# A change to a kernel

A Trainium2 kernel in Tile for eight cores. Each change is traced through the code before it is run; then its result is given, and at the end why.

## The inputs

From the reference program:

~~~python
D_MODEL = 1024
BATCH = 1
SEQ = 256
DEPTH = 2
CHUNK = 64
Q_BLOCK = 128
NORM_EPS = 1e-6
D_RNN = D_MODEL
LRU_BLOCKS = 16
LRU_BLOCK_DIM = D_RNN // LRU_BLOCKS
CONV_WIDTH = 4
LRU_C = 8.0
DIFF_HEADS = 8
DIFF_HEAD_DIM = D_MODEL // DIFF_HEADS // 2
DIFF_WIDTH = DIFF_HEADS * 2 * DIFF_HEAD_DIM
SWA_Q_HEADS = 16
SWA_KV_HEADS = 2
SWA_HEAD_DIM = 64
SWA_GROUP = SWA_Q_HEADS // SWA_KV_HEADS
WINDOW = 128
WINDOW_CHUNKS = WINDOW // CHUNK
REL_BUCKETS = 32
REL_MAX_DISTANCE = 1024
N_ATTN_HEADS = DIFF_HEADS + SWA_Q_HEADS
N_BRANCHES = 3
PEER_HEADS = 8
PEER_N_KEYS = 128
PEER_N_EXPERTS = PEER_N_KEYS * PEER_N_KEYS
PEER_TOPK = 16
PEER_D_KEY = 256
PEER_HALF = PEER_D_KEY // 2
PEER_BLOCK = 128
SPLITS = (D_RNN, D_RNN, DIFF_WIDTH, DIFF_WIDTH, DIFF_WIDTH,
          SWA_Q_HEADS * SWA_HEAD_DIM, SWA_KV_HEADS * SWA_HEAD_DIM, SWA_KV_HEADS * SWA_HEAD_DIM)
D_IN_PROJ = sum(SPLITS)
kernel_name = "hybrid_lru_diffattn_swa_peer_block"
~~~

The reference program's inputs, by name, type and shape, before any split over the cores:

~~~text
x: bfloat16 [1, 256, 1024]
rel_bias: bfloat16 [32, 24]
final_norm_g: bfloat16 [1024]
norm_mix_g: bfloat16 [2, 1024]
w_in: bfloat16 [2, 1024, 6400]
conv_w: bfloat16 [2, 4, 1024]
conv_b: bfloat16 [2, 1024]
lru_wx: bfloat16 [2, 16, 64, 64]
lru_bx: bfloat16 [2, 16, 64]
lru_wa: bfloat16 [2, 16, 64, 64]
lru_ba: bfloat16 [2, 16, 64]
lru_a_param: bfloat16 [2, 1024]
diff_lambda: bfloat16 [2, 4, 64]
diff_subln_g: bfloat16 [2, 128]
swa_sinks: bfloat16 [2, 16]
w_gate: bfloat16 [2, 1024, 3072]
b_gate: bfloat16 [2, 3072]
w_branch: bfloat16 [2, 3, 1024, 1024]
w_out: bfloat16 [2, 1024, 1024]
norm_ffn_g: bfloat16 [2, 1024]
peer_wq: bfloat16 [2, 1024, 2048]
peer_subkeys: bfloat16 [2, 8, 2, 128, 128]
peer_u: bfloat16 [2, 16384, 1024]
peer_v: bfloat16 [2, 16384, 1024]
~~~

## The kernel

This version passes the check below.

~~~python
import math
import numpy as np
import concourse.bass as bass
import concourse.masks as masks
from concourse import mybir
from concourse.kernels.custom_comms import mesh
ALL = ("core_a", "core_b", "hbm")
GROUPS = [list(range(8))]
BF = mybir.dt.bfloat16
HF = mybir.dt.float16
F32 = mybir.dt.float32
U32 = mybir.dt.uint32
ACTF = mybir.ActivationFunctionType
OP = mybir.AluOpType
AX = mybir.AxisListType
P = 128
D = 1024
NT = 256
TL = 32
DEPTH = 2
EPS = 1e-6
NEG = -1.0e30
def input_shard_spec():
    return {
        "x": (None, ALL, None),
        "w_branch": (None, None, None, ALL),
        "w_out": (None, ALL, None),
        "peer_wq": (None, None, ALL),
        "peer_subkeys": (None, ALL, None, None, None),
        "peer_u": (None, ALL, None),
        "peer_v": (None, ALL, None),
        "conv_w": (None, None, ALL),
        "conv_b": (None, ALL),
        "lru_wx": (None, ALL, None, None),
        "lru_wa": (None, ALL, None, None),
        "lru_bx": (None, ALL, None),
        "lru_ba": (None, ALL, None),
        "lru_a_param": (None, ALL),
        "swa_sinks": (None, ALL),
    }
def _buckets():
    rel = np.arange(-255, 257)
    n = np.abs(rel)
    nf = np.maximum(n, 1).astype(np.float32)
    large = 8 + (np.log(nf / np.float32(8)) / np.float32(math.log(1024 / 8)) * np.float32(8)).astype(np.int32)
    large = np.minimum(large, 15)
    b = np.where(rel > 0, 16, 0) + np.where(n < 8, n, large)
    oh = np.zeros((32, 512), np.float32)
    oh[b, np.arange(512)] = 1.0
    return np.ascontiguousarray(oh[:, :384])
def kernel(tc, ins, outs):
    nc = tc.nc
    out = outs[0]
    V, S, G, T = nc.vector, nc.scalar, nc.gpsimd, nc.tensor
    pid = nc.sync.partition_id()
    bfnp = mybir.dt.np(BF)
    oh_dram = nc.inline_tensor(_buckets().astype(bfnp), name="rel_onehot")
    skew = nc.dram_tensor("bias_skew", [3, P, 384], BF)
    import contextlib
    with contextlib.ExitStack() as st:
        cst = st.enter_context(tc.sbuf_pool(name="cst", bufs=1))
        wp = st.enter_context(tc.sbuf_pool(name="wp", bufs=1))
        up = st.enter_context(tc.sbuf_pool(name="up", bufs=8))
        xp = st.enter_context(tc.sbuf_pool(name="xp", bufs=1))
        ac = st.enter_context(tc.sbuf_pool(name="ac", bufs=1))
        sm = st.enter_context(tc.sbuf_pool(name="sm", bufs=2))
        ps = st.enter_context(tc.psum_pool(name="ps", bufs=4))
        pt = st.enter_context(tc.psum_pool(name="pt", bufs=1))
        bk = st.enter_context(tc.psum_pool(name="bk", bufs=3))
        x_own = ac.tile([TL, D], BF, name="x_own", tag="big1")
        Y = nc.sync
        Y.dma_start(out=x_own[:], in_=ins["x"][0])
        rowsn = cst.tile([16, P], BF, name="rowsn")
        rowsf = cst.tile([24, P], BF, name="rowsf")
        rows = cst.tile([24, P], BF, name="rows")
        tab = cst.tile([32, 3], BF, name="tab")
        oh = ac.tile([32, 384], BF, name="oh", tag="hh")
        lap = cst.tile([P, DEPTH], BF, name="lap")
        S.dma_start(out=rowsn[0:16, :], in_=ins["norm_mix_g"].rearrange("l (k p) -> (l k) p", p=P))
        apid = nc.scalar.partition_id()
        S.dma_start(out=tab[:, 0:1], in_=ins["rel_bias"][:, bass.ds(apid, 1)], allow_slow_non_contiguous=True)
        S.dma_start(out=tab[:, 1:3], in_=ins["rel_bias"][:, bass.ds(apid * 2 + 8, 2)], allow_slow_non_contiguous=True)
        S.dma_start(out=oh[:], in_=oh_dram[:])
        lamb = ac.tile([P, DEPTH, 4, 64], BF, name="lamb", tag="big2")
        sinkb = cst.tile([P, DEPTH, 2], BF, name="sinkb")
        wlru = ac.tile([P, 2, DEPTH, 64], BF, name="wlru", tag="gb")
        def small_loads(part):
            if part == 0:
                Y.dma_start(out=rowsf[0:16, :], in_=ins["norm_ffn_g"].rearrange("l (k p) -> (l k) p", p=P))
                Y.dma_start(out=rowsf[16:24, :], in_=ins["final_norm_g"].rearrange("(k p) -> k p", p=P))
                Y.dma_start(out=lap[:], in_=ins["lru_a_param"].rearrange("l p -> p l"), allow_slow_non_contiguous=True)
                Y.dma_start(out=rows[0:8, :], in_=ins["conv_w"].rearrange("l j p -> (l j) p"))
                Y.dma_start(out=rows[8:10, :], in_=ins["conv_b"][:, :])
                Y.dma_start(out=rows[10:12, :], in_=ins["lru_bx"].rearrange("l n j -> l (n j)"))
                Y.dma_start(out=rows[12:14, :], in_=ins["lru_ba"].rearrange("l n j -> l (n j)"))
                Y.dma_start(out=rows[14:16, :], in_=ins["diff_subln_g"][:, :])
                for l in range(DEPTH):
                    Y.dma_start(out=rows[16 + 3 * l:19 + 3 * l, :],
                                in_=ins["b_gate"][l].rearrange("(n c) -> n c", n=3)[:, bass.ds(pid * 128, 128)])
            else:
                Y.dma_start(out=wlru[:, 0], in_=ins["lru_wx"].rearrange("l n i j -> (n i) l j"))
                Y.dma_start(out=wlru[:, 1], in_=ins["lru_wa"].rearrange("l n i j -> (n i) l j"))
                Y.dma_start(out=lamb[:], in_=ins["diff_lambda"][:].rearrange("l a d -> (l a d)").partition_broadcast(P))
                Y.dma_start(out=sinkb[:], in_=ins["swa_sinks"][:].rearrange("l h -> (l h)").partition_broadcast(P))
        W = {}
        chains = {}
        def load(depth, out, in_, behind=None, key="w"):
            chain = chains.setdefault(key, [])
            d = nc.sync.dma_start(out=out, in_=in_)
            i = d.ins
            names = [chain[-depth]] if len(chain) >= depth else []
            if behind is not None:
                names.append(behind.ins.name)
            for n in names:
                tc.add_manual_dep(i, n, mybir.DependencyInfo(mybir.DependencyClass.Sync, mybir.DependencyReason.DATA))
            chain.append(i.name)
            return d
        def load_in(l, behind=None):
            w = W[l] = {}
            win = wp.tile([P, 8, 1024], BF, name="win")
            src = ins["w_in"][l].rearrange("(k p) n -> p k n", p=P)
            kv = pid // 4
            for slot, base in [(0, 0), (2, 2048), (3, 3072)]:
                if l == 0 and slot == 3:
                    small_loads(0)
                load(4 if l == 0 else 3, win[:, :, slot * 128:(slot + 1) * 128], src[:, :, bass.ds(pid * 128 + base, 128)], behind)
            if l == 0:
                small_loads(1)
            load(3, win[:, :, 640:768], src[:, :, bass.ds(pid * 128 + 5120, 128)], behind)
            for slot, base in [(12, 6144), (14, 6272)]:
                load(3, win[:, :, slot * 64:(slot + 1) * 64], src[:, :, bass.ds(kv * 64 + base, 64)], behind)
            for slot, base in [(1, 1024), (4, 4096)]:
                load(3, win[:, :, slot * 128:(slot + 1) * 128], src[:, :, bass.ds(pid * 128 + base, 128)], behind)
            w["win"] = win
        def load_mid(l, behind=None):
            w = W[l]
            wg = wp.tile([P, 8, 3, 128], BF, name="wg")
            gsrc = ins["w_gate"][l].rearrange("(k p) n -> p k n", p=P)
            for n in range(3):
                w["first"] = load(3, wg[:, :, n, :], gsrc[:, :, bass.ds(pid * 128 + n * 1024, 128)], behind)
            w["wg"] = wg
            if l == 0:
                load_u(0, 0, 4, w["first"])
            wb = wp.tile([P, 3, 8, 128], BF, name="wb")
            for n in (2, 1, 0):
                load(3, wb[:, n, :, :], ins["w_branch"][l, n].rearrange("(p r) d -> p r d", p=P), behind)
            w["wb"] = wb
            if l:
                load_late(l, behind)
        def load_late(l, behind=None):
            w = W[l]
            if l == 0:
                load_u(0, 4, 8, behind)
            wo = wp.tile([P, 8, 128], BF, name="wo")
            load(3, wo[:], ins["w_out"][l].rearrange("p (k m) -> p k m", k=8), behind)
            w["wo"] = wo
            wq = wp.tile([P, 8, 256], BF, name="wq")
            for z in range(2):
                load(3, wq[:, 4 * z:4 * z + 4], ins["peer_wq"][l, 512 * z:512 * z + 512].rearrange("(k p) n -> p k n", p=P), behind)
            w["wq"] = wq
            sk = wp.tile([P, 2, 128], BF, name="sk")
            w["last"] = load(3, sk[:], ins["peer_subkeys"][l, 0].rearrange("c k d -> k c d"), behind)
            w["sk"] = sk
            if l == 0:
                load_u(0, 8, 16, behind)
        def load_u(l, lo, hi, behind=None):
            W[l].setdefault("un", [])
            for j in range(lo, hi):
                un = up.tile([P, D], BF, name="un")
                W[l]["un_last"] = load(2, un[:], ins["peer_u"][l, j * 128:(j + 1) * 128], behind, "u")
                W[l]["un"].append(un)
        def load_v(l, behind=None):
            vt = wp.tile([P, 16, D], BF, name="vt")
            for j in range(16):
                load(4, vt[:, j, :], ins["peer_v"][l, j * 128:(j + 1) * 128], behind, "v")
            W[l]["v"] = vt
        load_in(0)
        load_mid(0)
        S.preload_act_table_set("sqrt_and_others")
        ident = cst.tile([P, P], BF, name="ident")
        masks.make_identity(nc, ident[:])
        ones = cst.tile([P, P], BF, name="ones")
        V.memset(ones[:], 1.0 / 1024.0)
        iota_i = ac.tile([P, P], mybir.dt.int32, name="iota_i", tag="g2")
        G.iota(iota_i[:], pattern=[[1, P]], base=0, channel_multiplier=0)
        cand = []
        for h in range(2):
            cd = cst.tile([P, P], F32, name=f"cand{h}")
            G.memset(cd[:], NEG)
            cand.append(cd)
        eps = cst.tile([P, 1], F32, name="eps")
        V.memset(eps[:], EPS)
        expo = cst.tile([P, 2], F32, name="expo")
        V.memset(expo[:, 0:1], -0.5)
        V.memset(expo[:, 1:2], 0.5)
        gains = cst.tile([P, 40], F32, name="gains")
        prow = pt.tile([P, 16], BF, name="prow", tag="pt")
        T.transpose(prow[:], rowsn[0:16, :], ident[0:16, 0:16])
        V.tensor_copy(gains[:, 0:16], prow[:])
        gmix, gffn, gfin = gains[:, 0:16], gains[:, 16:32], gains[:, 32:40]
        xT = xp.tile([P, 8, TL], F32, name="xT0")
        px = bk.tile([P, 8, TL], BF, name="px", tag="bk")
        for k in range(8):
            T.transpose(px[:, k, :], x_own[:, k * 128:(k + 1) * 128], ident[0:TL, 0:TL])
        V.tensor_copy(xT[:], px[:])
        normed = []
        def squares_of(xT, by_token):
            sq = ac.tile([P, 8, TL], BF, name="sq")
            for z in range(2):
                part = (slice(None), slice(None), slice(16 * z, 16 * z + 16)) if by_token else (slice(None), slice(4 * z, 4 * z + 4))
                V.tensor_tensor(sq[part], xT[part], xT[part], OP.mult)
            return sq
        def norm(xT, g, dst, table, by_token):
            sq = squares_of(xT, by_token)
            xg = ac.tile([P, 8, TL], F32, name="xg")
            G.tensor_tensor(xg[:], xT[:], g.unsqueeze(2).broadcast_to([P, 8, TL]), OP.mult)
            pn = ps.tile([P, TL], F32, name="pn", tag="ps")
            for k in range(8):
                end = T.matmul(pn[:], ones[:], sq[:, k, :], start=(k == 0), stop=(k == 7))
            rs = sm.tile([P, TL], F32, name="rs")
            root = S.activation(rs[:], pn[:], ACTF.Sqrt, bias=eps[:])
            with tc.issue_after(root.ins):
                S.preload_act_table_set(table)
            V.reciprocal(rs[:], rs[:])
            done = V.tensor_tensor(dst, xg[:], rs[:].unsqueeze(1).broadcast_to([P, 8, TL]), OP.mult)
            normed.extend([end.ins, root.ins, done.ins])
            return sq, end
        def allgather(dst, src, pat="R p f -> S p R f", stream=None, sizes=None):
            mesh.tile_mesh_allgather_device(tc, dst, src, pat, sizes, replica_groups=GROUPS, stream=stream)
        def alltoall(dst, src, pat=None, stream=None):
            mesh.tile_mesh_alltoall_device(tc, dst, src, pat, replica_groups=GROUPS, stream=stream)
        def busy(n, lhs, rhs):
            wm = pt.tile([P, 256], F32, name="wm", tag="pt")
            for _ in range(n):
                T.matmul(wm[:], lhs, rhs, start=True, stop=True)
        def gather_norm(xT, g, fill=None):
            hT = ac.tile([P, 256], HF, name="hT")
            sq, end = norm(xT, g, hT[:].rearrange("p (k t) -> p k t", k=8), "natural_log_exp_and_others" if fill is None else "exp_and_others" if fill[1] == 4 else "gelu_apprx_tanh_and_others", fill is not None and fill[1] == 4)
            if fill is None:
                W["sq"] = sq[:]
            else:
                W[fill[0]]["mark"] = end.ins
                turn(*fill)
                busy(4, ones[:], sq[:])
            hA = ac.tile([P, 8, 256], HF, name="hA")
            allgather(hA[:], hT[:])
            return hA[:].rearrange("p r (k t) -> p r k t", k=8)
        def send_half(z, psend):
            pr = ac.tile([P, 8, P], HF, name=f"pr{z}")
            alltoall(pr[:], psend[:], stream=f"p{z}")
            return pr
        def add_half(pr, dst, src):
            pp = ps.tile([P, P], F32, name="pp", tag="ps")
            for r in range(8):
                T.matmul(pp[:], identh[:], pr[:, r, :], start=(r == 0), stop=(r == 7))
            V.tensor_tensor(dst, pp[:].rearrange("p (k t) -> p k t", k=dst.shape[1]), src, OP.add)
        hA0 = gather_norm(xT, gmix[:, 0:8])
        ab = cst.tile([P, DEPTH], F32, name="ab")
        with tc.issue_after(normed[1]):
            S.activation(ab[:], lap[:], ACTF.Abs)
        with tc.issue_after(normed[1]):
            S.activation(ab[:], ab[:], ACTF.Exp, scale=-1.0)
        with tc.issue_after(normed[1]):
            logged = S.activation(ab[:], ab[:], ACTF.Ln, bias=1.0)
        identh = cst.tile([P, P], HF, name="identh")
        with tc.issue_after(normed[2]):
            V.tensor_copy(identh[:], ident[:])
        ioe = cst.tile([P, P, 8], HF, name="ioe")
        with tc.issue_after(normed[2]):
            V.tensor_copy(ioe[:], iota_i[:].unsqueeze(2).broadcast_to([P, P, 8]))
        io16 = cst.tile([P, 16, 16], HF, name="io16")
        with tc.issue_after(normed[2]):
            V.tensor_copy(io16[:], iota_i[:, 0:16].unsqueeze(2).broadcast_to([P, 16, 16]))
        ls4 = cst.tile([P, DEPTH], F32, name="ls4")
        with tc.issue_after(normed[2]):
            V.tensor_scalar(ls4[:], lap[:], -1.0, 0.0, OP.mult, OP.max)
        V.tensor_tensor(ls4[:], ls4[:], ab[:], OP.add)
        V.tensor_scalar(ls4[:], ls4[:], -4.0, None, OP.mult)
        with tc.issue_after(logged.ins):
            S.preload_act_table_set("exp_and_others")
        bias = cst.tile([P, 3, 257], BF, name="bias")
        brep = ac.tile([P, 3, 384], BF, name="brep", tag="big0")
        for h in range(3):
            pb = ps.tile([P, 384], F32, name="pb", tag="ps")
            with tc.issue_after(normed[0]):
                pbs = T.matmul(pb[:], tab[:, h:h + 1].broadcast_to([32, P]), oh[:], start=True, stop=True)
            (V.tensor_copy if h == 1 else S.copy)(brep[:, h, :], pb[:])
        G.dma_start(out=skew[:].rearrange("h p f -> p h f"), in_=brep[:])
        base = skew[0].flatten()
        src = bass.AP(tensor=base.tensor, offset=127, ap=[[383, P], [P * 384, 3], [1, 256]])
        G.dma_start(out=bias[:, :, 0:256], in_=src)
        G.memset(bias[0:64, :, 192:256], NEG)
        G.memset(bias[64:128, 1:3, 64:128], NEG)
        with tc.issue_after(pbs.ins):
            busy(10, ones[:], W["sq"])
        prow3 = bk.tile([P, 24], BF, name="prow3", tag="bk")
        with tc.issue_after(pbs.ins):
            T.transpose(prow3[:], rowsf[:], ident[0:24, 0:24])
        V.tensor_copy(gains[:, 16:40], prow3[:])
        prow2 = bk.tile([P, 22], BF, name="prow2", tag="bk")
        with tc.issue_after(pbs.ins):
            T.transpose(prow2[:], rows[0:22, :], ident[0:22, 0:22])
        cols = cst.tile([P, 24], F32, name="cols")
        V.tensor_copy(cols[:, 0:22], prow2[:])
        convw, convb = cols[:, 0:8], cols[:, 8:10]
        lbx, lba, subg = cols[:, 10:12], cols[:, 12:14], cols[:, 14:16]
        bg = cst.tile([P, DEPTH, 3], F32, name="bg")
        V.tensor_scalar(bg[:], cols[:, 16:22].rearrange("p (l n) -> p l n", l=DEPTH), 0.5, None, OP.mult)
        hbx = cst.tile([P, DEPTH], F32, name="hbx")
        V.tensor_scalar(hbx[:], lbx, 0.5, None, OP.mult)
        hba = cst.tile([P, DEPTH], F32, name="hba")
        V.tensor_scalar(hba[:], lba, 0.5, None, OP.mult)
        convd = cst.tile([P, DEPTH * 4, P], BF, name="convd")
        for j in range(DEPTH * 4):
            V.tensor_scalar(convd[:, j, :], ident[:], convw[:, j:j + 1], None, OP.mult)
        wxa = []
        for l in range(DEPTH):
            t = cst.tile([P, 2, P], BF, name=f"wxa{l}")
            V.memset(t[:], 0.0)
            for g in range(2):
                for b in range(2):
                    V.tensor_copy(t[b * 64:(b + 1) * 64, g, b * 64:(b + 1) * 64], wlru[b * 64:(b + 1) * 64, g, l, :])
            wxa.append(t)
        lpr = ac.tile([P, DEPTH, 2, 64], F32, name="lpr", tag="precv")
        V.tensor_tensor(lpr[:], lamb[:, :, 0:4:2, :], lamb[:, :, 1:4:2, :], OP.mult)
        lsum = cst.tile([P, DEPTH, 2], F32, name="lsum")
        V.tensor_reduce(lsum[:], lpr[:], AX.X, OP.add)
        S.activation(lsum[:], lsum[:], ACTF.Exp)
        lam = cst.tile([P, DEPTH], F32, name="lam")
        V.tensor_tensor(lam[:], lsum[:, :, 0], lsum[:, :, 1], OP.subtract)
        sg = cst.tile([P, DEPTH], F32, name="sg")
        for l in range(DEPTH):
            li = 0.8 - 0.6 * math.exp(-0.3 * l)
            V.tensor_scalar(lam[:, l:l + 1], lam[:, l:l + 1], li, None, OP.add)
            V.tensor_scalar(sg[:, l:l + 1], subg[:, l:l + 1], 1.0 - li, None, OP.mult)
        kz = cst.tile([P, 2, 256], HF, name="kz")
        skz = cst.tile([P, 2, 256], HF, name="skz")
        G.memset(kz[:], 0.0)
        G.memset(skz[:], 0.0)
        def prepare(l):
            w = W[l]
            w["uT"] = wp.tile([P, 8, 2048], BF, name="uT", tag="uT")
        def turn(l, lo, hi, quiet=False):
            w = W[l]
            for e in range(lo, hi):
                un = w["un"][e]
                pu = bk.tile([P, 8, P], BF, name="pu_t", tag="bk")
                with tc.issue_after(w["mark"]):
                    for k in range(8):
                        w["turned"] = T.transpose(pu[:, k, :], un[:, k * 128:(k + 1) * 128], ident[:])
                for q in range(2):
                    dst, src = w["uT"][:, 4 * q:4 * q + 4, e * 128:(e + 1) * 128], pu[:, 4 * q:4 * q + 4, :]
                    if q and not quiet:
                        V.tensor_copy(dst, src)
                    else:
                        S.copy(dst, src)
        def mixing(l, hA, xT):
            w = W[l]
            win = w["win"]
            def projT(dst, slot):
                for k in range(8):
                    T.matmul(dst, win[:, k, slot * 128:(slot + 1) * 128], hA[:, :, k, :], start=(k == 0), stop=(k == 7))
            G.tensor_copy(bias[:, 1:3, 256:257], sinkb[:, l, :].unsqueeze(2))
            def attend(kind, qq, kk):
                probs = []
                w_ = 257 if kind == "s" else 256
                pr2 = ac.tile([P, 2, 2, w_], HF, name=f"pr_{kind}", tag="oh0" if kind == "d" else "oh1")
                at2 = ac.tile([P, 2, 1 if kind == "d" else 2, 256], HF, name=f"at_{kind}", tag="oh2" if kind == "s" else "at_d")
                for qb in (1, 0):
                    if kind == "d":
                        k0, nk, b0, extra = 0, (256 if qb else 128), (0 if qb else 128), 0
                    else:
                        k0, nk, b0, extra = (64 if qb else 0), (192 if qb else 128), (64 if qb else 128), 1
                    pscore = ps.tile([P, 2, nk + extra], F32, name=f"psc_{kind}{qb}", tag="ps")
                    bsrc = bias[:, 0:1, b0:b0 + nk].broadcast_to([P, 2, nk]) if kind == "d" else bias[:, 1:3, b0:b0 + nk + extra]
                    T.matmul(pscore[:], ident[:], bsrc, start=True, stop=False)
                    T.matmul(pscore[:, :, 0:nk], qq[:, qb * 128:(qb + 1) * 128], kk[:, :, k0:k0 + nk], start=False, stop=True)
                    mx = sm.tile([P, 2], F32, name=f"mx_{kind}{qb}")
                    V.tensor_reduce(mx[:], pscore[:], AX.X, OP.max, negate=True)
                    pr = pr2[:, qb]
                    zz = sm.tile([P, 2], F32, name=f"zz_{kind}{qb}")
                    if kind == "s" and qb:
                        G.memset(pr[:, :, 0:64], 0.0)
                    for a in range(2):
                        S.activation(pr[:, a, k0:k0 + nk + extra], pscore[:, a, :], ACTF.Exp, bias=mx[:, a:a + 1],
                                     accum_out=zz[:, a:a + 1])
                    rz = sm.tile([P, 2], F32, name=f"rz_{kind}{qb}")
                    V.reciprocal(rz[:], zz[:])
                    span = 256 if qb else 128
                    if kind == "d":
                        V.tensor_tensor(rz[:, 1:2], rz[:, 1:2], lam[:, l:l + 1], OP.mult)
                        V.tensor_scalar(pr[:, 1, 0:span], pr[:, 1, 0:span], rz[:, 1:2], None, OP.mult)
                        at = at2[:, qb]
                        V.scalar_tensor_tensor(at[:, 0, 0:span], pr[:, 0, 0:span], rz[:, 0:1], pr[:, 1, 0:span], OP.mult, OP.subtract)
                    else:
                        at = at2[:, qb]
                        for a in range(2):
                            V.tensor_scalar(at[:, a, 0:span], pr[:, a, 0:span], rz[:, a:a + 1], None, OP.mult)
                    probs.append(at)
                return probs
            hC = ac.tile([P, 8, 256], HF, name="hC", tag="precv")
            arrived = V.tensor_copy(hC[:].rearrange("p k (r t) -> p k r t", r=8), hA.rearrange("p r k t -> p k r t"))
            for slot in (12, 14):
                with tc.issue_after(arrived.ins):
                    V.tensor_copy(win[:, :, slot * 64 + 64:slot * 64 + 128], win[:, :, slot * 64:slot * 64 + 64])
            px = bk.tile([P, 256], F32, name="plx", tag="bk")
            projT(px[:], 0)
            xb = ac.tile([P, 260], HF, name="xb")
            V.memset(xb[:, 0:4], 0.0)
            S.copy(xb[:, 4:260], px[:])
            pq = ps.tile([P, 2, 256], F32, name="pq", tag="ps")
            projT(pq[:, 0, :], 2)
            projT(pq[:, 1, :], 3)
            qT = ac.tile([P, 256], HF, name="qT")
            S.activation(qT[:], pq[:, 0, :], ACTF.Copy, scale=0.125)
            V.tensor_copy(kz[0:64, 0, :], pq[0:64, 1, :])
            V.tensor_copy(kz[64:128, 1, :], pq[64:128, 1, :])
            pc = bk.tile([P, 256], F32, name="pc", tag="bk")
            for j in range(4):
                T.matmul(pc[:], convd[:, l * 4 + j, :], xb[:, 1 + j:257 + j], start=(j == 0), stop=(j == 3))
            xc = ac.tile([P, 256], HF, name="xc")
            S.activation(xc[:], pc[:], ACTF.Identity, bias=convb[:, l:l + 1])
            pq2 = ps.tile([P, 2, 256], F32, name="pq2", tag="ps")
            projT(pq2[:, 0, :], 5)
            projT(pq2[:, 1, :], 6)
            sqT = ac.tile([P, 256], HF, name="sqT")
            S.activation(sqT[:], pq2[:, 0, :], ACTF.Copy, scale=0.125)
            V.tensor_copy(skz[0:64, 0, :], pq2[0:64, 1, :])
            V.tensor_copy(skz[64:128, 1, :], pq2[64:128, 1, :])
            pg = ps.tile([P, 2, 256], F32, name="pg", tag="ps")
            T.matmul(pg[:, 0, :], wxa[l][:, 0, :], xc[:], start=True, stop=True)
            T.matmul(pg[:, 1, :], wxa[l][:, 1, :], xc[:], start=True, stop=True)
            tx = ac.tile([P, 256], F32, name="tx")
            ta = ac.tile([P, 256], F32, name="ta", tag="ta")
            S.activation(ta[:], pg[:, 1, :], ACTF.Tanh, bias=hba[:, l:l + 1], scale=0.5)
            S.activation(tx[:], pg[:, 0, :], ACTF.Tanh, bias=hbx[:, l:l + 1], scale=0.5)
            aatl = ac.tile([P, 2, 256], F32, name="aatl", tag="oh3")
            aa, tl = aatl[:, 0], aatl[:, 1]
            S.activation(aa, ta[:], ACTF.Exp, bias=ls4[:, l:l + 1], scale=ls4[:, l:l + 1])
            S.activation(tl, ta[:], ACTF.Tanh, bias=ls4[:, l:l + 1], scale=ls4[:, l:l + 1])
            G.tensor_scalar(tx[:], tx[:], 1.0, None, OP.add)
            G.tensor_tensor(tx[:], tx[:], xc[:], OP.mult)
            a2 = ac.tile([P, 256], F32, name="a2")
            V.tensor_tensor(a2[:], aa, aa, OP.mult)
            V.scalar_tensor_tensor(a2[:], a2[:], 1.0, tl, OP.add, OP.mult)
            squares = V.tensor_scalar(a2[:], a2[:], -0.25, 0.0, OP.mult, OP.max)
            probs_d = attend("d", qT, kz)
            pgb = bk.tile([P, 256], F32, name="pgb", tag="bk")
            projT(pgb[:], 1)
            gb = ac.tile([P, 256], HF, name="gb")
            S.copy(gb[:], pgb[:])
            gq = ac.tile([P, 256], F32, name="gq", tag="xg")
            G.tensor_tensor(gq[:], gb[:], gb[:], OP.mult)
            G.tensor_scalar(gq[:], gq[:], 0.044715, 1.0, OP.mult, OP.add)
            G.tensor_tensor(gq[:], gq[:], gb[:], OP.mult)
            probs_s = attend("s", sqT, skz)
            if l:
                load_mid(l, arrived)
            wg, wb = w["wg"], w["wb"]
            vv = ac.tile([P, 2, 256], HF, name="vv")
            pv = bk.tile([P, 2, 256], F32, name="pv", tag="bk")
            for tt in range(2):
                for k in range(8):
                    T.matmul(pv[:, tt, 0:128], hC[:, k, tt * 128:(tt + 1) * 128], win[:, k, 512:640], start=(k == 0), stop=(k == 7))
                for k in range(8):
                    T.matmul(pv[:, tt, 128:256], hC[:, k, tt * 128:(tt + 1) * 128], win[:, k, 896:1024], start=(k == 0), stop=(k == 7))
            V.tensor_copy(vv[:, :, 0:128], pv[:, :, 0:128])
            V.tensor_copy(vv[:, :, 128:256], pv[:, :, 128:256])
            if l == 0:
                prepare(0)
            g2 = ac.tile([P, 256], HF, name="g2", tag="g2")
            tanh = S.activation(g2[:], gq[:], ACTF.Tanh, scale=math.sqrt(2.0 / math.pi))
            with tc.issue_after(tanh.ins):
                S.preload_act_table_set("sqrt_and_others")
            G.tensor_scalar(g2[:], g2[:], 0.5, 0.5, OP.mult, OP.add)
            G.tensor_tensor(g2[:], g2[:], gb[:], OP.mult)
            gt, pgts = {}, {}
            def gate(n, after):
                half = pgts.setdefault(n // 2, None)
                if half is None:
                    half = pgts[n // 2] = bk.tile([P, 2, 256], F32, name="pgt", tag="bk")
                for k in range(8):
                  with tc.issue_after(after.ins):
                    w["gate"] = T.matmul(half[:, n % 2, :], wg[:, k, n, :], hA[:, :, k, :], start=(k == 0), stop=(k == 7))
            pT = {}
            def flip(kind, p1, p0):
                nh = 1 if kind == "d" else 2
                ptr = (pt if kind == "d" else bk).tile([P, nh, 384], HF, name=f"ptr_{kind}", tag="pt" if kind == "d" else "bk")
                for a in range(nh):
                    T.transpose(ptr[:, a, 128:256], p1[:, a, 0:128], identh[:])
                    T.transpose(ptr[:, a, 256:384], p1[:, a, 128:256], identh[:])
                    w["flip"] = T.transpose(ptr[:, a, 0:128], p0[:, a, 0:128], identh[:])
                tsb = ac.tile([P, nh, 384], HF, name=f"tsb_{kind}")
                with tc.issue_after(squares.ins) if kind == "s" else contextlib.nullcontext():
                    w["flipped"] = V.tensor_copy(tsb[:], ptr[:])
                pT[kind] = tsb
            flip("d", *probs_d)
            gate(2, w["flip"])
            pd = ps.tile([P, 2, 128], F32, name="po_d", tag="ps")
            T.matmul(pd[:, 0, :], pT["d"][:, 0, 0:128], vv[:, 0, 0:128], start=True, stop=True)
            T.matmul(pd[:, 1, :], pT["d"][:, 0, 128:256], vv[:, 0, 0:128], start=True, stop=False)
            T.matmul(pd[:, 1, :], pT["d"][:, 0, 256:384], vv[:, 1, 0:128], start=False, stop=True)
            flip("s", *probs_s)
            po = ps.tile([P, 2, 256], F32, name="po_s", tag="ps")
            for a in range(2):
                T.matmul(po[:, a, 0:128], vv[:, 0, 128:256], pT["s"][:, a, 0:128], start=True, stop=True)
                T.matmul(po[:, a, 128:256], vv[:, 0, 128:256], pT["s"][:, a, 128:256], start=True, stop=False)
                po_last = T.matmul(po[:, a, 128:256], vv[:, 1, 128:256], pT["s"][:, a, 256:384], start=False, stop=True)
            gate(0, po_last)
            gate(1, po_last)
            oswa = ac.tile([P, 256], HF, name="oswa")
            S.copy(oswa[0:64, :], po[0:64, 0, :])
            S.copy(oswa[64:128, :], po[64:128, 1, :])
            od2 = ac.tile([P, 128], BF, name="od2")
            dss = sm.tile([P, 2], F32, name="dss")
            for qb in range(2):
                S.activation(od2[:], pd[:, qb, :], ACTF.Square, accum_out=dss[:, qb:qb + 1])
            drs = sm.tile([P, 2], F32, name="drs")
            V.tensor_scalar(dss[:], dss[:], 1.0 / 128.0, EPS, OP.mult, OP.add)
            G.tensor_tensor(drs[:], dss[:], expo[:, 0:1].broadcast_to([P, 2]), OP.pow)
            on = ac.tile([P, 2, 128], HF, name="on")
            for qb in range(2):
                V.tensor_scalar(on[:, qb, :], pd[:, qb, :], drs[:, qb:qb + 1], None, OP.mult)
            pot = pt.tile([P, 256], HF, name="pot", tag="pt")
            for qb in range(2):
                T.transpose(pot[:, qb * 128:(qb + 1) * 128], on[:, qb, :], identh[:])
            odiff = ac.tile([P, 256], HF, name="odiff")
            odone = S.activation(odiff[:], pot[:], ACTF.Copy, scale=sg[:, l:l + 1])
            if l == 0:
                load_late(0, odone)
            wo = w["wo"]
            if True:
                root = S.activation(a2[:], a2[:], ACTF.Sqrt)
            for n in (2, 0, 1):
                gt[n] = ac.tile([P, 256], HF, name=f"gt{n}")
                with tc.issue_after(odone.ins):
                    S.activation(gt[n][:], pgts[n // 2][:, n % 2, :], ACTF.Tanh, bias=bg[:, l, n:n + 1], scale=0.5)
            with tc.issue_after(w["flipped"].ins):
                V.tensor_tensor(tx[:], tx[:], a2[:], OP.mult)
            hh = ac.tile([P, 256], F32, name="hh", tag="hh")
            V.tensor_tensor_scan(hh[:], aa, tx[:], 0.0, OP.mult, OP.add)
            olru = ac.tile([P, 256], HF, name="olru")
            V.tensor_tensor(olru[:], g2[:], hh[:], OP.mult)
            oall = []
            for n, o in enumerate((olru, odiff, oswa)):
                oa = ac.tile([P, 8, 256], HF, name=f"oa{n}", tag=f"big{n}")
                oall.append((oa, o))
            for n in (2, 0, 1):
                oa, o = oall[n]
                allgather(oa[:], o[:], "R (a b) f -> S (R a) b f", stream=f"b{n}", sizes={"a": 16})
            if l == 0:
                w["mark"] = w["gate"].ins
                turn(l, 0, 4)
            if l:
                busy(8, ident[:], win[:, 0, 0:256])
            ms = []
            for n in (2, 0, 1):
                pu = bk.tile([P, 256], F32, name="pu", tag="bk")
                for r in range(8):
                    T.matmul(pu[:], wb[:, n, r, :], oall[n][0][:, r, :], start=(r == 0), stop=(r == 7))
                m_ = ac.tile([P, 256], HF, name=f"m{n}")
                mix = V.scalar_tensor_tensor(m_[:], gt[n][:], 1.0, pu[:], OP.add, OP.mult)
                ms.append(m_)
            V.tensor_tensor(ms[0][:], ms[0][:], ms[1][:], OP.add)
            pairs = []
            for k in range(4):
                pair = ps.tile([P, 2, 256], F32, name="pw", tag="ps")
                for j in range(2):
                    T.matmul(pair[:, j, :], wo[:, 2 * k + j, :], ms[0][:], start=(j == 0), stop=False)
                pairs.append(pair)
            prs = []
            for z in range(2):
                psend = ac.tile([P, 8, P], HF, name=f"psend{z}")
                for y in range(2):
                    k = 2 * z + y
                    pair = pairs[k]
                    for j in range(2):
                        last = T.matmul(pair[:, j, :], wo[:, 2 * k + j, :], ms[2][:], start=False, stop=(j == 1))
                    dst = psend[:].rearrange("p s (k t) -> p k s t", k=4)[:, 2 * y:2 * y + 2]
                    src = pair[:].rearrange("p k (s t) -> p k s t", s=8)
                    if y:
                        S.activation(dst, src, ACTF.Copy, scale=0.5)
                    else:
                        V.tensor_scalar(dst, src, 0.5, None, OP.mult)
                prs.append(send_half(z, psend))
            w["mark"] = last.ins
            turn(l, *((8, 12) if l else (4, 10)))
            xn = xp.tile([P, 8, TL], F32, name=f"xTm{l}")
            for z in range(2):
                add_half(prs[z], xn[:, 4 * z:4 * z + 4], xT[:, 4 * z:4 * z + 4])
            return xn
        def topk(h, psc, w):
            v16 = sm.tile([P, 2, 16], F32, name="v16")
            i16 = sm.tile([P, 2, 16], U32, name="i16")
            s2 = sm.tile([P, 2, 128], F32, name="s2")
            for c in range(2):
                w["top"] = V.max(v16[:, c, 0:8], psc[c][:, h, :])
                V.max_index(i16[:, c, 0:8], v16[:, c, 0:8], psc[c][:, h, :])
                V.match_replace(s2[:, c, :], v16[:, c, 0:8], psc[c][:, h, :], NEG)
                V.max(v16[:, c, 8:16], s2[:, c, :])
                V.max_index(i16[:, c, 8:16], v16[:, c, 8:16], s2[:, c, :])
            ibx = sm.tile([P, 2, 16, 16], HF, name="ibx")
            S.copy(ibx[:], i16[:].unsqueeze(3).broadcast_to([P, 2, 16, 16]))
            cd = cand[h]
            c2 = sm.tile([P, P], F32, name="c2")
            V.tensor_tensor(cd[:, 0:64].rearrange("p (a b) -> p a b", a=4),
                            v16[:, 0, 0:4].unsqueeze(2).broadcast_to([P, 4, 16]),
                            v16[:, 1, :].unsqueeze(1).broadcast_to([P, 4, 16]), OP.add)
            V.tensor_tensor(cd[:, 64:128].rearrange("p (b a) -> p b a", b=4)[:, :, 4:16],
                            v16[:, 0, 4:16].unsqueeze(1).broadcast_to([P, 4, 12]),
                            v16[:, 1, 0:4].unsqueeze(2).broadcast_to([P, 4, 12]), OP.add)
            t16 = sm.tile([P, 16], F32, name="t16")
            p16 = sm.tile([P, 16], U32, name="p16")
            V.max(t16[:, 0:8], cd[:])
            V.max_index(p16[:, 0:8], t16[:, 0:8], cd[:])
            V.match_replace(c2[:], t16[:, 0:8], cd[:], NEG)
            V.max(t16[:, 8:16], c2[:])
            V.max_index(p16[:, 8:16], t16[:, 8:16], c2[:])
            nm = sm.tile([P, 1], F32, name="nm")
            S.activation(nm[:], t16[:, 0:1], ACTF.Copy, scale=-1.0)
            zz = sm.tile([P, 1], F32, name="pz")
            S.activation(t16[:], t16[:], ACTF.Exp, bias=nm[:], accum_out=zz[:])
            ru = sm.tile([P, 2, 16], U32, name="ru")
            V.tensor_scalar(ru[:, 0], p16[:], 4, None, OP.logical_shift_right)
            V.tensor_scalar(ru[:, 1], p16[:], 15, None, OP.bitwise_and)
            rf = sm.tile([P, 2, 16], HF, name="rf")
            V.tensor_copy(rf[:], ru[:])
            d_ = sm.tile([P, 16], HF, name="d_")
            V.tensor_tensor(d_[:], rf[:, 1], rf[:, 0], OP.subtract)
            w4 = sm.tile([P, 16], HF, name="w4")
            V.tensor_scalar(w4[:], rf[:, 0], 4.0, 4.0, OP.is_ge, OP.mult)
            V.scalar_tensor_tensor(d_[:], rf[:, 0], 4.0, d_[:], OP.is_ge, OP.mult)
            V.tensor_tensor(w4[:], rf[:, 1], w4[:], OP.subtract)
            code = sm.tile([P, 2, 16], HF, name="code")
            V.tensor_tensor(code[:, 0], rf[:, 0], d_[:], OP.add)
            V.tensor_tensor(code[:, 1], w4[:], d_[:], OP.subtract)
            pk = sm.tile([P, 3, 16], HF, name="pk")
            eq = sm.tile([P, 2, 16, 16], HF, name="eq")
            for c in range(2):
                V.tensor_tensor(eq[:, c], io16[:], code[:, c].unsqueeze(1).broadcast_to([P, 16, 16]), OP.is_equal)
            V.tensor_tensor(eq[:], eq[:], ibx[:], OP.mult)
            with nc.allow_low_precision(reason="one nonzero integer below 128 per sum"):
                V.tensor_reduce(pk[:, 0:2, :], eq[:].rearrange("p c a k -> p c k a"), AX.X, OP.add)
            V.reciprocal(zz[:], zz[:])
            V.tensor_scalar(pk[:, 2, :], t16[:], zz[:], None, OP.mult)
            psl = pt.tile([16, 3, P], HF, name="psl", tag="pt")
            for f in range(3):
                T.transpose(psl[:, f, :], pk[:, f, :], identh[:])
            sl = sm.tile([16, 8, 3, 16], HF, name="sl")
            S.copy(sl[:].rearrange("k s f t -> k f s t"), psl[:].rearrange("k f (s t) -> k f s t", s=8))
            slr = sm.tile([P, 3, 16], HF, name="slr")
            alltoall(slr[:].rearrange("p f t -> p (f t)"), sl[:].rearrange("k s f t -> k s (f t)"),
                     "R p S e -> S (R p) e", stream=f"l{h}")
            return slr
        def gates(h, slr, w):
            gs = ac.tile([P, 8, 16, 16], HF, name=f"gs{h}", tag=f"big{h}")
            for g in range(2):
                A = ac.tile([P, P, 8], HF, name="ohA", tag=f"oh{2 * g}")
                B = ac.tile([P, P, 8], HF, name="ohB", tag=f"oh{2 * g + 1}")
                tt = slice(8 * g, 8 * g + 8)
                V.tensor_tensor(A[:], ioe[:], slr[:, 0, tt].unsqueeze(1).broadcast_to([P, P, 8]), OP.is_equal)
                V.tensor_tensor(B[:], ioe[:], slr[:, 1, tt].unsqueeze(1).broadcast_to([P, P, 8]), OP.is_equal)
                V.tensor_tensor(A[:], A[:], slr[:, 2, tt].unsqueeze(1).broadcast_to([P, P, 8]), OP.mult)
                for q in range(2):
                    pgm = ps.tile([P, 4, P], F32, name="pgm", tag="ps")
                    for j in range(4):
                        w["gated"] = T.matmul(pgm[:, j, :], B[:, :, 4 * q + j], A[:, :, 4 * q + j], start=True, stop=True)
                    t0 = 8 * g + 4 * q
                    S.copy(gs[:, :, :, t0:t0 + 4].rearrange("p s i t -> p t s i"),
                           pgm[:].rearrange("p t (s i) -> p t s i", s=8))
            gr = ac.tile([P, 8, 256], HF, name=f"gr{h}", tag="gr1" if h else "precv")
            alltoall(gr[:], gs[:].rearrange("p s i t -> p s (i t)"), stream=f"g{h}")
            return gr
        def peer(l, hA, xT):
            w = W[l]
            wq, uT = w["wq"], w["uT"]
            pk_ = pt.tile([P, 2, P], BF, name="psk", tag="pt")
            for c in range(2):
                T.transpose(pk_[:, c, :], w["sk"][:, c, :], ident[:])
            skT = ac.tile([P, 2, P], BF, name="skTp")
            V.tensor_copy(skT[:], pk_[:])
            qT = ac.tile([P, 2, 2, P], HF, name="pqT")
            scores = []
            for c in range(2):
                pq = ps.tile([P, 256], F32, name="ppq", tag="ps")
                for k in range(8):
                    T.matmul(pq[:], wq[:, k, c * 128:(c + 1) * 128], hA[:, :, k, :], start=(k == 0), stop=(k == 7))
                dst = qT[:, c].rearrange("p h (s t) -> p s h t", s=8)
                src = pq[:].rearrange("p (s h t) -> p s h t", s=8, h=2)
                S.copy(dst, src)
                psc = ps.tile([P, 2, 128], F32, name="ppsc", tag="ps")
                for h in range(2):
                    scored = T.matmul(psc[:, h, :], qT[:, c, h, :], skT[:, c, :], start=True, stop=True)
                scores.append(psc)
            lists = [topk(0, scores, w)]
            load_v(l, w["top"])
            gr = [gates(0, lists[0], w)]
            gated = w["gated"]
            lists.append(topk(1, scores, w))
            gr.append(gates(1, lists[1], w))
            ge = ac.tile([P, 16, 256], HF, name="ge", tag="big2")
            for e2 in range(8):
                if l == 0 and e2 in (2, 3, 4):
                    w["mark"] = acted.ins
                    turn(l, 11 + e2, 12 + e2, True)
                pa = bk.tile([P, 2, 256], F32, name="pa", tag="bk")
                with tc.issue_after(gated.ins) if e2 == 7 else contextlib.nullcontext():
                    for j in range(2):
                        e = e2 * 2 + j
                        for k in range(8):
                            acted = T.matmul(pa[:, j, :], uT[:, k, e * 128:(e + 1) * 128], hA[:, :, k, :], start=(k == 0), stop=(k == 7))
                S.activation(ge[:, e2 * 2:e2 * 2 + 2, :], pa[:], ACTF.Gelu_apprx_tanh)
            vt = w["v"]
            xn = xp.tile([P, 8, TL], F32, name=f"xTp{l}")
            prs = []
            gv = ge[:].rearrange("p i (r h t) -> p i h r t", r=8, h=2)
            for h in range(2):
                grv = gr[h][:].rearrange("p r (i t) -> p i r t", i=16)
                for q in range(4):
                    first = V.tensor_tensor(gv[:, 4 * q:4 * q + 4, h], gv[:, 4 * q:4 * q + 4, h], grv[:, 4 * q:4 * q + 4], OP.mult)
                if l + 1 < DEPTH and h == 0:
                    load_in(l + 1, first)
                    load_u(l + 1, 0, 16)
                psend = ac.tile([P, 8, P], HF, name=f"psend{h}")
                for b in range(4):
                    if h and b == 3:
                        add_half(prs[0], xn[:, :, 0:16], xT[:, :, 0:16])
                    py = ps.tile([P, 2, P], F32, name="py", tag="ps")
                    for j in range(2):
                        dt_ = 2 * b + j
                        for e in range(16):
                            last = T.matmul(py[:, j, :], vt[:, e, dt_ * 128:(dt_ + 1) * 128], gv[:, e, h], start=(e == 0), stop=(e == 15))
                    S.copy(psend[:].rearrange("p s (k t) -> p k s t", k=8)[:, 2 * b:2 * b + 2], py[:].rearrange("p k (s t) -> p k s t", s=8))
                prs.append(send_half(h, psend))
            if l + 1 == DEPTH:
                S.preload_act_table_set("sqrt_and_others")
                with tc.issue_after(last.ins):
                    busy(14, identh[:], gv[:, 0:2, 1])
            else:
                prepare(l + 1)
                W[l + 1]["mark"] = last.ins
                turn(l + 1, 0, 4)
            add_half(prs[1], xn[:, :, 16:32], xT[:, :, 16:32])
            return xn
        for l in range(DEPTH):
            hA = gather_norm(xT, gmix[:, l * 8:(l + 1) * 8], (l, 4, 8)) if l else hA0
            xT = mixing(l, hA, xT)
            hA = gather_norm(xT, gffn[:, l * 8:(l + 1) * 8], (l, 12 if l else 10, 16 if l else 13))
            xT = peer(l, hA, xT)
        sq = squares_of(xT, True)
        yT = ac.tile([P, 8, TL], HF, name="yT")
        V.tensor_tensor(yT[:], xT[:], gfin.unsqueeze(2).broadcast_to([P, 8, TL]), OP.mult)
        pn = ps.tile([TL, 1], F32, name="pf", tag="ps")
        for k in range(8):
            T.matmul(pn[:], sq[:, k, :], ones[:, 0:1], start=(k == 0), stop=(k == 7))
        rs = sm.tile([TL, 1], F32, name="rf1")
        S.activation(rs[:], pn[:], ACTF.Sqrt, bias=eps[0:TL])
        V.reciprocal(rs[:], rs[:])
        pys = []
        for z in range(2):
            py = (bk if z else pt).tile([TL, 4, P], HF, name=f"pyt{z}", tag="bk" if z else "pt")
            for k in range(4):
                T.transpose(py[:, k, :], yT[:, 4 * z + k, :], identh[:])
            pys.append(py)
        yo = ac.tile([TL, 8, P], BF, name="yo", tag="big1")
        for z in range(2):
            lo = 4 * z
            if z:
                S.activation(yo[:, 4:8], pys[1][:], ACTF.Copy, scale=rs[:])
            else:
                V.tensor_scalar(yo[:, 0:4], pys[0][:], rs[:], None, OP.mult)
            ya = wp.tile([TL, 8, 512], BF, name=f"ya{z}", tag="uT" if z else "vt")
            allgather(ya[:], yo[:, lo:lo + 4].rearrange("t k d -> t (k d)"), stream=f"y{z}")
            nc.sync.dma_start(out=out[0].rearrange("(r t) d -> t r d", t=TL)[:, :, 512 * z:512 * z + 512], in_=ya[:])
~~~

## The check

Each version is built for the chip and then run in the instruction-level simulator with its race detector on. The run must end, and the outputs must be finite and agree with the reference within bounds. A version can fail by a data race, a semaphore race, a deadlock, NaN or inf, wrong values, a read of memory that it has not written, or a refusal by the build. The simulator fills memory that was never written with NaN and refuses most reads of bytes that still belong to an earlier tile. Tile gives a tile its slot at its first write; tiles of one tag take their slots in the order in which the code first writes them, while other ready work may be reordered; a deadlock over slots is found when the kernel is built.

## Change 1, to the kernel above

~~~diff
--- before.py
+++ after.py
@@ -91,13 +91,13 @@
                 Y.dma_start(out=lap[:], in_=ins["lru_a_param"].rearrange("l p -> p l"), allow_slow_non_contiguous=True)
                 Y.dma_start(out=rows[0:8, :], in_=ins["conv_w"].rearrange("l j p -> (l j) p"))
                 Y.dma_start(out=rows[8:10, :], in_=ins["conv_b"][:, :])
+            else:
                 Y.dma_start(out=rows[10:12, :], in_=ins["lru_bx"].rearrange("l n j -> l (n j)"))
                 Y.dma_start(out=rows[12:14, :], in_=ins["lru_ba"].rearrange("l n j -> l (n j)"))
                 Y.dma_start(out=rows[14:16, :], in_=ins["diff_subln_g"][:, :])
                 for l in range(DEPTH):
                     Y.dma_start(out=rows[16 + 3 * l:19 + 3 * l, :],
                                 in_=ins["b_gate"][l].rearrange("(n c) -> n c", n=3)[:, bass.ds(pid * 128, 128)])
-            else:
                 Y.dma_start(out=wlru[:, 0], in_=ins["lru_wx"].rearrange("l n i j -> (n i) l j"))
                 Y.dma_start(out=wlru[:, 1], in_=ins["lru_wa"].rearrange("l n i j -> (n i) l j"))
                 Y.dma_start(out=lamb[:], in_=ins["diff_lambda"][:].rearrange("l a d -> (l a d)").partition_broadcast(P))
@@ -120,13 +120,12 @@
             win = wp.tile([P, 8, 1024], BF, name="win")
             src = ins["w_in"][l].rearrange("(k p) n -> p k n", p=P)
             kv = pid // 4
-            for slot, base in [(0, 0), (2, 2048), (3, 3072)]:
-                if l == 0 and slot == 3:
+            for slot, base in [(0, 0), (2, 2048), (3, 3072), (5, 5120)]:
+                if l == 0 and slot == 5:
                     small_loads(0)
-                load(4 if l == 0 else 3, win[:, :, slot * 128:(slot + 1) * 128], src[:, :, bass.ds(pid * 128 + base, 128)], behind)
+                load(6 if l == 0 else 3, win[:, :, slot * 128:(slot + 1) * 128], src[:, :, bass.ds(pid * 128 + base, 128)], behind)
             if l == 0:
                 small_loads(1)
-            load(3, win[:, :, 640:768], src[:, :, bass.ds(pid * 128 + 5120, 128)], behind)
             for slot, base in [(12, 6144), (14, 6272)]:
                 load(3, win[:, :, slot * 64:(slot + 1) * 64], src[:, :, bass.ds(kv * 64 + base, 64)], behind)
             for slot, base in [(1, 1024), (4, 4096)]:
@@ -140,7 +139,7 @@
                 w["first"] = load(3, wg[:, :, n, :], gsrc[:, :, bass.ds(pid * 128 + n * 1024, 128)], behind)
             w["wg"] = wg
             if l == 0:
-                load_u(0, 0, 4, w["first"])
+                load_u(0, 0, 3, w["first"])
             wb = wp.tile([P, 3, 8, 128], BF, name="wb")
             for n in (2, 1, 0):
                 load(3, wb[:, n, :, :], ins["w_branch"][l, n].rearrange("(p r) d -> p r d", p=P), behind)
@@ -150,7 +149,7 @@
         def load_late(l, behind=None):
             w = W[l]
             if l == 0:
-                load_u(0, 4, 8, behind)
+                load_u(0, 3, 8, behind)
             wo = wp.tile([P, 8, 128], BF, name="wo")
             load(3, wo[:], ins["w_out"][l].rearrange("p (k m) -> p k m", k=8), behind)
             w["wo"] = wo
@@ -348,12 +347,8 @@
                 with tc.issue_after(w["mark"]):
                     for k in range(8):
                         w["turned"] = T.transpose(pu[:, k, :], un[:, k * 128:(k + 1) * 128], ident[:])
-                for q in range(2):
-                    dst, src = w["uT"][:, 4 * q:4 * q + 4, e * 128:(e + 1) * 128], pu[:, 4 * q:4 * q + 4, :]
-                    if q and not quiet:
-                        V.tensor_copy(dst, src)
-                    else:
-                        S.copy(dst, src)
+                dst = w["uT"][:, :, e * 128:(e + 1) * 128]
+                (S.copy if quiet or e % 2 else V.tensor_copy)(dst, pu[:])
         def mixing(l, hA, xT):
             w = W[l]
             win = w["win"]
@@ -550,7 +545,7 @@
                 allgather(oa[:], o[:], "R (a b) f -> S (R a) b f", stream=f"b{n}", sizes={"a": 16})
             if l == 0:
                 w["mark"] = w["gate"].ins
-                turn(l, 0, 4)
+                turn(l, 0, 3)
             if l:
                 busy(8, ident[:], win[:, 0, 0:256])
             ms = []
@@ -584,7 +579,7 @@
                         V.tensor_scalar(dst, src, 0.5, None, OP.mult)
                 prs.append(send_half(z, psend))
             w["mark"] = last.ins
-            turn(l, *((8, 12) if l else (4, 10)))
+            turn(l, *((8, 12) if l else (3, 9)))
             xn = xp.tile([P, 8, TL], F32, name=f"xTm{l}")
             for z in range(2):
                 add_half(prs[z], xn[:, 4 * z:4 * z + 4], xT[:, 4 * z:4 * z + 4])
@@ -617,9 +612,10 @@
             V.max(t16[:, 8:16], c2[:])
             V.max_index(p16[:, 8:16], t16[:, 8:16], c2[:])
             nm = sm.tile([P, 1], F32, name="nm")
-            S.activation(nm[:], t16[:, 0:1], ACTF.Copy, scale=-1.0)
+            S.activation(nm[:], t16[:, 0:1], ACTF.Copy, scale=-0.5)
             zz = sm.tile([P, 1], F32, name="pz")
-            S.activation(t16[:], t16[:], ACTF.Exp, bias=nm[:], accum_out=zz[:])
+            th = sm.tile([P, 16], F32, name="th")
+            S.activation(th[:], t16[:], ACTF.Tanh, bias=nm[:], scale=0.5)
             ru = sm.tile([P, 2, 16], U32, name="ru")
             V.tensor_scalar(ru[:, 0], p16[:], 4, None, OP.logical_shift_right)
             V.tensor_scalar(ru[:, 1], p16[:], 15, None, OP.bitwise_and)
@@ -641,6 +637,10 @@
             V.tensor_tensor(eq[:], eq[:], ibx[:], OP.mult)
             with nc.allow_low_precision(reason="one nonzero integer below 128 per sum"):
                 V.tensor_reduce(pk[:, 0:2, :], eq[:].rearrange("p c a k -> p c k a"), AX.X, OP.add)
+            V.tensor_scalar(t16[:], th[:], -1.0, 1.0, OP.mult, OP.add)
+            V.reciprocal(t16[:], t16[:])
+            V.scalar_tensor_tensor(t16[:], th[:], 1.0, t16[:], OP.add, OP.mult)
+            V.tensor_reduce(zz[:], t16[:], AX.X, OP.add)
             V.reciprocal(zz[:], zz[:])
             V.tensor_scalar(pk[:, 2, :], t16[:], zz[:], None, OP.mult)
             psl = pt.tile([16, 3, P], HF, name="psl", tag="pt")
@@ -745,7 +745,7 @@
         for l in range(DEPTH):
             hA = gather_norm(xT, gmix[:, l * 8:(l + 1) * 8], (l, 4, 8)) if l else hA0
             xT = mixing(l, hA, xT)
-            hA = gather_norm(xT, gffn[:, l * 8:(l + 1) * 8], (l, 12 if l else 10, 16 if l else 13))
+            hA = gather_norm(xT, gffn[:, l * 8:(l + 1) * 8], (l, 12 if l else 9, 16 if l else 13))
             xT = peer(l, hA, xT)
         sq = squares_of(xT, True)
         yT = ac.tile([P, 8, TL], HF, name="yT")
~~~

### Trace

1. The hunks, in order.
 - `small_loads`: the loads of `rows[10:22]` move from part 0 to part 1.
 - `load_in`: slot 5 joins the first loop, part 0 now goes out before slot 5, and the chain depth for l == 0 goes from 4 to 6; the separate 640:768 load goes.
 - `load_mid`/`load_late`: the `un` split changes from 0–4, 4–8 to 0–3, 3–8.
 - `turn`: two half copies become one copy of `pu[:]` (bank tag "bk") into `uT`, engine by parity of e.
 - `mixing`: turn ranges become 0–3 and 3–9 for l = 0.
 - `topk`: Exp with `accum_out` becomes Tanh into new tile `th` (pool `sm`, bufs 2), then four Vector operations form exp and its sum.
 - main loop: gather_norm turns 9–13 for l = 0.

2. `small_loads`. Rows written by part 0: 0:8 and 8:10. By part 1: 10:12, 12:14, 14:16, then 16 + 3l to 19 + 3l, that is 16:19 and 19:22. `T.transpose(prow2[:], rows[0:22, :], ident[0:22, 0:22])` reads 0:22, all written. The `for l in range(DEPTH)` sits inside `small_loads`, whose own local l does not touch the l of `load_in`. Both parts are still called for l == 0: part 0 at `slot == 5`, part 1 after the loop. The readers `prow3`, `prow2`, `wlru`, `lamb` are traced later, after `load_in(0)`, so every producer precedes its reader in trace order.

3. `load_in` columns. Slot 5 gives `win[:, :, 640:768]` from `pid * 128 + 5120`, width 128: identical to the removed load. Slots 0, 2, 3, 5, then 12, 14 (768:832, 896:960), then 1 and 4 (128:256, 512:640). The gaps 832:896 and 960:1024 are filled by the Vector copies in `mixing`. The whole 1024 columns are covered as before.
 Chain: `names = [chain[-depth]] if len(chain) >= depth else []`. With depth 6, the four first loads of l = 0 find len 0–3 and take no dependency. Then depth 3 at len 4 takes chain[1], an earlier load. Every edge points backwards, so no cycle comes from the chain. For l = 1 depth is 3 and the chain is long; `behind` is `first`, the gating product of layer 0, traced earlier.

4. `un` slots. Pool `up` has bufs 8. Could the new split exhaust slots before any release? Layer 0: load_u(0,3) takes e0–e2; load_late's (3,8) takes e3–e7, eight in all; then load_u(0,8,16) needs e0's release, by `turn(l, 0, 3)`, traced later in `mixing`. In the earlier code the eight were also taken first and 8–16 waited for turn. The DMAs of e8 onward sit on the sync queue. What else on that queue must complete before turn 0–3? `load_late(0, odone)` issues wo, wq, sk before `load_u(0, 8, 16)` in trace order. After it, in trace order, come the allgathers of b2, b0, b1; the internals of mesh are not shown, so which queue they use cannot be read. If those were behind e8 on the queue, e8 would wait for turn(0), which depends on the mark `w["gate"]`, e0 loaded and `bk` slots, none on the gathers. So e8–e10 are released by turn(0,3), with no dependency on the allgather.
 The fourth, e11, needs e3, turned by `turn(l, 3, 9)` whose `mark` is the last wo matmul, which depends on the branch gathers. Before, e11 was freed by turn 0–4. Does e11 on the sync queue block something needed for those gathers? The old code had e12 in the same position: waiting on e4, turned by `turn(l, 4, 10)` after the same `last`. The dependence already existed one element later, and the scheduler places a DMA when its slot is free rather than in code order, other ready work being reordered. The same wait shape with e11 closes no new edge: e3 needs `last`, `last` needs the gathers, and the gathers need the `o` tiles and none of the later `un`.

5. Coverage of turns, layer 0: 0–3, 3–9, 9–13, then e2 = 2, 3, 4 give `turn(l, 11 + e2, 12 + e2, True)`: 13, 14, 15. All sixteen once. Layer 1: 0–4 in peer, 4–8, 8–12, 12–16, unchanged. In layer 0's peer, first use of e13 is at e2 = 6 (e = 12, 13), after turn 13 at e2 = 2. Sound. `fill[1] == 4` picks the table and `by_token`; layer 0's ffn call now has 9, still not 4, so gelu table and channel halves as before.

6. The merged copy. `pu` is [P, 8, 128] BF: 2048 bytes, one bank. `dst = w["uT"][:, :, e * 128:(e + 1) * 128]` is [P, 8, 128]; shapes agree. Source PSUM, destination SBUF, on ScalarE or VectorE, both legal. It spans one bank, a single reader after eight transposes. The old form had Vector and Scalar on one bank; now one engine reads it, so bank conflict is less of a concern. With quiet, Scalar takes all, as before.

7. `topk` arithmetic. nm = −0.5·t_max; th = tanh(0.5·t − 0.5·t_max) = tanh((t − t_max)/2), argument ≤ 0, so th lies in (−1, 0]. Then t16 = 1 − th, in [1, 2]; reciprocal finite; (th + 1)·(1/(1 − th)) = e^(t − t_max). The identity holds. At the maximum th = 0 gives 1, so the sum is ≥ 1 and its reciprocal is finite. Is precision lost for low scores? For t − t_max = −8, 1 + th ≈ 6.7e−4; an fp32 th near −1 has spacing 6e−8, and the Trainium skill gives tanh a 4-ULP budget, so the error is about 2.4e−7, a small relative part; it matters only for weights that are themselves negligible.
 `nm` as bias is [P, 1] fp32, as before. `accum_out` is gone, and `zz` is now written by `V.tensor_reduce(zz[:], t16[:], AX.X, OP.add)`, fp32 [P,16] to [P,1], before `V.reciprocal(zz[:], zz[:])`. Output fp32 needs no low-precision allowance.

8. `t16` users. The raw scores in `t16` are last read by `max_index`, the nm copy and the Tanh; the Vector write of `1 − th` follows in trace and depends on `th`, hence on the Tanh. `V.scalar_tensor_tensor(t16[:], th[:], 1.0, t16[:], OP.add, OP.mult)` computes (th + 1)·t16 in place elementwise, operand and output at the same addresses. `th` is freshly written before both reads. Size: 64 bytes times 2 slots, padded small.

9. Table set: Tanh in place of Exp. The gelu table was preloaded for this stage, and a pass of the compiler places a load before any activation that needs one, so a value error does not follow.

10. Weighing. No printed line yields wrong numbers, an unwritten read or an illegal operand. The riskiest access is the e11 load, whose slot now frees only after `last`; step 4 closes it since e12 already waited likewise and `last` needs none of the later `un`. The forecast is a pass, with residual doubt on the sync-queue order against the unseen mesh code.

Verdict before the run: it passes the check (chance of passing: 86 in 100).

### Result

The version was refused by the build.

~~~text
ValueError: Not enough space for pool "sm" with 11.6875 kb per partition, max_allocated=0 in MemoryType.SB. There was 11.59375 kb per partition left
Pool allocated at kernel.py:77
~~~

## Trying a fix

The message says pool `sm` needs 11.6875 kb per partition while 11.59375 kb is left, so it is 96 bytes over. With every tile padded to 32 bytes, the `sm` tags add up to 5984 bytes per slot set; `bufs=2` doubles that to 11968 bytes, which is 11.6875 kb. The added line `th = sm.tile([P, 16], F32, name="th")` takes 64 bytes twice, or 128 bytes. Without it the pool needs 11840 bytes, 11.5625 kb, which fits with 32 bytes over. Step 8 of the trace called this small without a total. A repair has to hold the Tanh result in space that exists. The first 16 columns of `c2` serve: fp32, and unused after `V.max_index(p16[:, 8:16], t16[:, 8:16], c2[:])`. No other pool's need is raised.

~~~diff
--- before.py
+++ after.py
@@ -615,6 +615,5 @@
             S.activation(nm[:], t16[:, 0:1], ACTF.Copy, scale=-0.5)
             zz = sm.tile([P, 1], F32, name="pz")
-            th = sm.tile([P, 16], F32, name="th")
-            S.activation(th[:], t16[:], ACTF.Tanh, bias=nm[:], scale=0.5)
+            S.activation(c2[:, 0:16], t16[:], ACTF.Tanh, bias=nm[:], scale=0.5)
             ru = sm.tile([P, 2, 16], U32, name="ru")
             V.tensor_scalar(ru[:, 0], p16[:], 4, None, OP.logical_shift_right)
@@ -638,7 +637,7 @@
             with nc.allow_low_precision(reason="one nonzero integer below 128 per sum"):
                 V.tensor_reduce(pk[:, 0:2, :], eq[:].rearrange("p c a k -> p c k a"), AX.X, OP.add)
-            V.tensor_scalar(t16[:], th[:], -1.0, 1.0, OP.mult, OP.add)
+            V.tensor_scalar(t16[:], c2[:, 0:16], -1.0, 1.0, OP.mult, OP.add)
             V.reciprocal(t16[:], t16[:])
-            V.scalar_tensor_tensor(t16[:], th[:], 1.0, t16[:], OP.add, OP.mult)
+            V.scalar_tensor_tensor(t16[:], c2[:, 0:16], 1.0, t16[:], OP.add, OP.mult)
             V.tensor_reduce(zz[:], t16[:], AX.X, OP.add)
             V.reciprocal(zz[:], zz[:])
~~~

The pool returns to 11.5625 kb against 11.59375 kb left, so the build gets past the allocation. Tile orders the Tanh write after the last reads of `c2`, and the two later reads after the Tanh. The two calls of `topk` in a layer use separate slots, so the longer life of `c2` closes no cycle. What remains is a fault the refusal hid, above all in the new `un` order at the fourth slot; that looks unlikely. Chance of passing: 88 in 100.

The patched version passed the check.

The pass confirms that dropping the `th` slot lets the version build, and that the whole change, the new `un` order included, gives acceptable values; the patched version was not run on a chip. The patch cures the fault for the check and keeps every part of the change. It gives up a little freedom: Tanh now also waits for the last `max_index` on `c2`, whose slot is held longer. The 32-byte padding is inferred from the matching total.

## Why change 1 failed

The deciding rule comes from the message: a pool whose slots exceed the space left per partition is refused. A tile whose name is new, and which is given no `tag=`, is a new tag, and each tag of `sm` is held `bufs=2` times. Before the change every tag of `sm` had its place, with one 32-byte unit to spare; the diff adds one tag there and frees none.

On a chip. The build refuses this version, so no program exists and nothing reaches a chip.

The trace in hindsight. Step 8 went wrong: "Size: 64 bytes times 2 slots, padded small." It took the size as harmless without adding up the pools.

The printed shapes allow the sum. With 32-byte rounding, `cst` takes 12480 bytes, `wp` 100864, `up` 16384, `xp` 5120 and `ac` 66112: 200960 in all. With `sm`, the unchanged kernel stands at 212800. The Trainium skill's SBUF page puts usable space at about 208 KiB, 212992 bytes, so at most 192 bytes were free before the change, on an approximate limit, and at most 64 after it. The space that the message reports puts the real limit 160 bytes lower, at 212832; the printed code does not account for that difference. The sum alone would not have proved a refusal, but it would have shown a margin too thin to wave through.

Step 10's chosen risk, the e11 load, was not the fault: the patched version keeps that order and passes.

To carry over. When a change adds a new tag to an SBUF pool, or makes one larger, total every pool in bytes, counting each tag once per buffer. Do so even for a 64-byte tile when the kernel already stands within a few hundred bytes of the limit.
